# A change to a kernel

A Trainium2 kernel in Tile. Each change is traced through the code before it is run; then its result is given, and at the end why.

## The inputs

From the reference program:

~~~python
D_MODEL = 1024
BATCH = 1
SEQ = 512
DEPTH = 1
N_META = 16
GDN_HEADS = 8
GDN_DK = 128
GDN_DV = 128
CONV_WIDTH = 4
CHUNK = 64
ATT_HEADS = 8
ATT_KV_HEADS = 2
ATT_HD = 128
ATT_GROUP = ATT_HEADS // ATT_KV_HEADS
IDX_HEADS = 8
IDX_HD = 64
TOPK_MAX = 256
Q_BLOCK = 128
ROPE_THETA = 10000.0
D_FF = 4 * D_MODEL
EPS = 1e-6
GDN_QK_W = GDN_HEADS * GDN_DK
GDN_V_W = GDN_HEADS * GDN_DV
ATT_Q_W = ATT_HEADS * ATT_HD
ATT_KV_W = ATT_KV_HEADS * ATT_HD
SPLITS = (GDN_QK_W, GDN_QK_W, GDN_V_W, GDN_V_W, GDN_HEADS, GDN_HEADS,
          ATT_Q_W, ATT_KV_W, ATT_KV_W, IDX_HEADS * IDX_HD, IDX_HD, IDX_HEADS,
          D_MODEL, D_MODEL)
N_IN = sum(SPLITS)
kernel_name = "hybrid_gdn_dsa_gated_block"
_drawn_inputs = setup_inputs
def setup_inputs(seed: int = 0) -> dict:
    key = jax.random.key(seed)
    ks = jax.random.split(key, 20)
    f32 = jnp.float32
    def nrm(k, shape, scale):
        return jax.random.normal(k, shape, f32) * scale
    def gain(k, shape):
        return 1.0 + 0.02 * jax.random.normal(k, shape, f32)
    dt = jnp.exp(jax.random.uniform(ks[5], (DEPTH, GDN_HEADS), f32, math.log(1e-3), math.log(1e-1)))
    return {
        "x": jax.random.normal(ks[0], (BATCH, SEQ, D_MODEL), f32),
        "meta_tokens": nrm(ks[1], (N_META, D_MODEL), 1.0),
        "pre_mix_norm": gain(ks[2], (DEPTH, D_MODEL)),
        "w_in": nrm(ks[3], (DEPTH, D_MODEL, N_IN), D_MODEL ** -0.5),
        "conv_w": nrm(ks[4], (DEPTH, CONV_WIDTH, 2 * GDN_QK_W + GDN_V_W), CONV_WIDTH ** -0.5),
        "a_log": jnp.log(jax.random.uniform(ks[6], (DEPTH, GDN_HEADS), f32, 1.0, 16.0)),
        "dt_bias": jnp.log(jnp.expm1(dt)),
        "gdn_norm": gain(ks[7], (DEPTH, GDN_DV)),
        "w_branch_gdn": nrm(ks[8], (DEPTH, GDN_V_W, D_MODEL), GDN_V_W ** -0.5),
        "w_branch_dsa": nrm(ks[9], (DEPTH, ATT_Q_W, D_MODEL), ATT_Q_W ** -0.5),
        "w_out": nrm(ks[10], (DEPTH, D_MODEL, D_MODEL), D_MODEL ** -0.5),
        "post_mix_norm": gain(ks[11], (DEPTH, D_MODEL)),
        "pre_mlp_norm": gain(ks[12], (DEPTH, D_MODEL)),
        "w_up": nrm(ks[13], (DEPTH, D_MODEL, D_FF), D_MODEL ** -0.5),
        "w_down": nrm(ks[14], (DEPTH, D_FF, D_MODEL), D_FF ** -0.5),
        "post_mlp_norm": gain(ks[15], (DEPTH, D_MODEL)),
    }
def setup_inputs(seed=0):
    import zlib
    import numpy as np
    out = dict(_drawn_inputs(seed))
    spreads = {}
    factors = {'gdn_norm': 3.797, 'post_mix_norm': 3.79, 'pre_mlp_norm': 13.824, 'post_mlp_norm': 17.705}
    for name, (base, spread) in spreads.items():
        noise = np.random.default_rng([zlib.crc32(name.encode()), seed]).standard_normal(out[name].shape)
        drawn = base * np.exp(spread * noise) if base else spread * noise
        out[name] = __import__('jax').numpy.asarray(drawn.astype(out[name].dtype))
    for name, factor in factors.items():
        out[name] = (out[name] * factor).astype(out[name].dtype)
    return out
~~~

## The kernel

This version passes the check below. Parts that the changes do not touch are left out, as marked.

~~~python
import math
from contextlib import ExitStack
import numpy as np
import concourse.bass as bass
import concourse.tile as tile
from concourse import mybir
from concourse._compat import with_exitstack
F32 = mybir.dt.float32
F32R = mybir.dt.float32r
I32 = mybir.dt.int32
AF = mybir.ActivationFunctionType
ALU = mybir.AluOpType
AX = mybir.AxisListType
PSUM = bass.MemoryType.PSUM
DRAM = bass.MemoryType.DRAM
P = 128
D = 1024
KT = D // P
NM = 16
L = 512
T = NM + L
HT = T // 2
NH = 8
NT = L // P
DFF = 4096
EPS = 1e-6
BIG = 1e30
TOPK = 128
IDX_H = 8
IDX_D = 64
S4 = {"a": 4 * T, "b": 4 * L}
@with_exitstack
def hybrid_block(ctx: ExitStack, tc: tile.TileContext, io: dict):
    nc = tc.nc
    V, S, G, TE = nc.vector, nc.scalar, nc.gpsimd, nc.tensor
    def pool(name, bufs=1, stack=ctx, **kw):
        return stack.enter_context(tc.tile_pool(name=name, bufs=bufs, **kw))
    def f(ap):
        return ap.bitcast(F32)
    cst = pool("cst")
    wp = pool("wp")
    wk = pool("wk")
    pp = pool("pp", bufs=3, space=PSUM)
    sp = pool("sp", bufs=5, space=PSUM)
    dr = pool("dr", space=DRAM)
    gctx = ExitStack()
    slots = pool("slots", stack=gctx)
    nctx = ExitStack()
    npool = pool("npool", stack=nctx, side="right")
    def ptile(name, p=None):
        return (p or pp).tile([P, 512], F32, tag="ps", name=name)
    def stile(name):
        return ptile(name, sp)
    def const(name, shape, dt=F32, tag=None):
        return cst.tile(shape, dt, tag=tag or name, name=name)
# ... lines 56 to 58 left out
    tri1 = wk.tile([P, 2, P], F32, tag="tb", name="tri1", bufs=2)
# ... lines 60 to 64 left out
    S.activation(const("act", [P, 1]), one, AF.Square)
    gT = const("gT", [P, KT])
    nc.sync.dma_start(gT, io["preT"])
    convw = const("convw", [P, 24, 4])
    nc.gpsimd.dma_start(convw, io["convT"])
# ... lines 70 to 73 left out
    def wload(src, n, name, spare=False):
        raw = wp.tile([P, 1024], F32, tag="raw", name=f"raw_{name}", bufs=2)
        nc.sync.dma_start(raw[:, :n], src)
        if spare:
            hi = wk.tile([P, 1024], F32R, tag="tb", name=f"hi_{name}", bufs=2)
            lo = cst.tile([P, 1024], F32R, tag="st", name=f"lo_{name}", bufs=2)
        else:
            hi, lo = (wp.tile([P, 1024], F32R, tag="hl", name=f"{x}_{name}", bufs=5) for x in ("hi", "lo"))
        S.copy(hi[:, :n], raw[:, :n])
        V.tensor_tensor(lo[:, :n], raw[:, :n], f(hi[:, :n]), ALU.subtract)
        return hi, lo
    def rsqrt(out, a, shape, tag):
        p, n = shape
        y, t, h = (wk.tile([P, 40], F32, tag=f"rs_{x}", name=f"{x}_{tag}")[:p, :n] for x in "yth")
# ... lines 88 to 92 left out
                V.scalar_tensor_tensor(t, y, y, h, ALU.mult, ALU.mult)
            else:
                V.tensor_tensor(t, y, y, ALU.mult)
                V.tensor_tensor(t, t, h, ALU.mult)
            V.scalar_tensor_tensor(out if it == 2 else y, t, 1.5, y, ALU.add, ALU.mult)
    def negabs(out, a):
        V.tensor_scalar(out.bitcast(I32), a.bitcast(I32), -(2**31), None, ALU.bitwise_or)
    def tokcols(t):
        return (0, NM) if t == 0 else (NM + (t - 1) * P, P)
    nhi = npool.tile([P, KT, T], F32R, name="nhi")
    nlo = npool.tile([P, KT, T], F32R, name="nlo")
    rb = const("rb", [P, T])
    sqs = wk.tile([P, T], F32, tag="ca", name="sqs", bufs=2)
    xr = slots.tile([P, KT, T], F32, tag="s1", name="xr")
    sq = [slots.tile([P, 4096], F32, tag=("s5", "s6")[x], name=f"sq{x}")[:, : 4 * T].rearrange("p (k t) -> p k t", t=T) for x in range(2)]
    for k in range(KT):
        nc.sync.dma_start(xr[:, k, :], io["hT"][:, k, :])
        if k == 0:
            w_misc = wload(io["w_misc"], 8 * 88, "misc")
        S.activation(nhi[:, k, :], xr[:, k, :], AF.Copy, scale=gT[:, k : k + 1])
        V.scalar_tensor_tensor(nlo[:, k, :], xr[:, k, :], gT[:, k : k + 1], f(nhi[:, k, :]), ALU.mult, ALU.subtract)
        if k in (0, 2, 4):
            G.tensor_tensor(sq[k // 4][:, k % 4, :], xr[:, k, :], xr[:, k, :], ALU.mult)
        else:
            S.activation(sq[k // 4][:, k % 4, :], xr[:, k, :], AF.Square)
        if k:
            V.tensor_tensor(sqs, sqs if k > 1 else sq[0][:, 0, :], sq[k // 4][:, k % 4, :], ALU.add)
    def token_scales():
        ssn = stile("ssn")
        rn_a = const("rn_a", [P, 5])
        rn = const("rn", [P, 5])
        V.memset(rn_a, 1.0)
        for t in range(5):
            c, n = tokcols(t)
            TE.matmul(ssn[:n, t : t + 1], sqs[:, c : c + n], one, start=True, stop=True)
        V.tensor_scalar(rn_a[:, 1:5], ssn[:, 1:5], 1.0 / D, EPS, ALU.mult, ALU.add)
        V.tensor_scalar(rn_a[:NM, 0:1], ssn[:NM, 0:1], 1.0 / D, EPS, ALU.mult, ALU.add)
        rsqrt(rn, rn_a, (P, 5), "n")
        def rows():
            pb, pc = stile("pb"), stile("pc")
            for t in range(5):
                c, n = tokcols(t)
                dg = wk.tile([P, P], F32, tag="cb", name=f"dg{t}", bufs=2)
                V.tensor_scalar(dg[:n, :n], ident[:n, :n], rn[:n, t : t + 1], None, ALU.mult)
                if t:
                    TE.matmul(pb[:, c - NM : c - NM + n], ones, dg, start=True, stop=True)
                else:
                    TE.matmul(pc[:, :n], ones[:n, :], dg[:n, :n], start=True, stop=True)
            S.copy(rb[:, :NM], pc[:, :NM])
            S.copy(rb[:, NM:], pb)
        return rn, rows
    marks, todo = [], []
    def later(keep=0, part=None):
        while len(todo) > keep:
            if part is None:
                todo.pop(0)()
            else:
                with tc.issue_after(marks[part].ins):
                    todo.pop(0)()
    def proj_a(w, name, moving=None, m=P, full=True):
        hi, lo = w
        mh, ml, base = moving if moving is not None else (nhi, nlo, 0 if full else NM)
        marks.clear()
        parts = [(ptile(f"pa_{name}_{i}"), c, HT) for i, c in enumerate((0, HT))] if full else [(ptile(f"pa_{name}"), 0, L)]
        for pt, c, n in parts:
            for k in range(KT):
                ws, ms = slice(k * m, (k + 1) * m), slice(base + c, base + c + n)
                TE.matmul(pt[:m, :n], hi[:, ws], mh[:, k, ms], start=(k == 0), stop=False)
                TE.matmul(pt[:m, :n], hi[:, ws], ml[:, k, ms], start=False, stop=False)
                mark = TE.matmul(pt[:m, :n], lo[:, ws], mh[:, k, ms], start=False, stop=(k == KT - 1))
                if k == KT - 1:
                    marks.append(mark)
        return parts
    misc = const("misc", [96, T])
    G.memset(misc[64:96, :], 0.0)
    for pt, c, n in proj_a(w_misc, "misc", m=88):
        S.copy(misc[:88, c : c + n], pt[:88, :n])
    scp = stile("scp")
    for t in range(1, 5):
        c, n = tokcols(t)
        TE.transpose(scp[:, (t - 1) * 32 : t * 32], misc[64:96, c : c + n], ident[64:96, 64:96])
    TE.transpose(scp[:NM, 128:160], misc[64:96, 0:NM], ident[64:96, 64:96])
    sc = const("sc", [P, 5, 32])
    G.memset(sc[:, 0, :], 0.0)
    rn, scale_rows = token_scales()
    rn3 = rn.rearrange("p (a o) -> p a o", o=1)
    V.tensor_tensor(sc[:, 1:5, :], scp[:, 0:128].rearrange("p (a b) -> p a b", b=32), rn3[:, 1:5].to_broadcast([P, 4, 32]), ALU.mult)
    V.tensor_scalar(sc[:NM, 0, :], scp[:NM, 128:160], rn[:NM, 0:1], None, ALU.mult)
    scale_rows()
    def small(name, n=5):
        return const(name, [P, n, NH])
    beta, gg, t1, t2, t3 = (small(x) for x in ("beta", "gg", "t1", "t2", "t3"))
    S.activation(t1, sc[:, :, 0:8], AF.Tanh, scale=0.5)
# ... lines 186 to 196 left out
    V.scalar_tensor_tensor(t3, t3, 1.0, t1, ALU.add, ALU.mult)
    V.tensor_scalar(gg, gg, 0.0, None, ALU.max)
    V.scalar_tensor_tensor(gg, t3, 2.0, gg, ALU.mult, ALU.add)
    ea = const("ea", [P, NH])
# ... lines 201 to 215 left out
    S.activation(egl, gl, AF.Exp)
    V.tensor_tensor(kts, gl, gc, ALU.subtract)
    last_exp = S.activation(kts, kts, AF.Exp)
    gtp = stile("gtp")
    TE.transpose(gtp[:32, 0:P], gc[:, 1:5, :].rearrange("p a b -> p (a b)"), ident)
    TE.transpose(gtp[:NH, P : P + NM], gc[:NM, 0, :], ident[:NM, :NM])
    gts = wk.tile([32, P + NM], F32, tag="cb", name="gts", bufs=2)
    V.tensor_copy(gts[:, 0:P], gtp[:32, 0:P])
    V.tensor_copy(gts[:NH, P : P + NM], gtp[:NH, P : P + NM])
    gcd = dr.tile([32, P], F32, name="gcd")
    gcdm = dr.tile([NH, NM], F32, name="gcdm")
    G.dma_start(gcd, gts[:, 0:P])
    G.dma_start(gcdm, gts[:NH, P : P + NM])
    E = slots.tile([P, 32, P], F32, tag="s2", name="E")
    for h in range(NH):
        G.dma_start(E[:, 4 * h : 4 * h + 4, :], gcd.rearrange("(o j h) c -> h o j c", o=1, h=NH)[h].broadcast_to([P, NT, P]))
    zsp = cst.tile([P, 1024], F32, tag="st", name="zsp", bufs=2)[:NM]
    Em, Lmm = (zsp[:, o : o + P].rearrange("p (h s) -> p h s", s=NM) for o in (768, 896))
    G.dma_start(Em, gcdm.rearrange("(o a) b -> o a b", o=1).broadcast_to([NM, NH, NM]))
    V.tensor_tensor(Em, Em, gc[:NM, 0, :].rearrange("p (h o) -> p h o", o=1).to_broadcast([NM, NH, NM]), ALU.subtract)
    negabs(Em, Em)
    def decay_abs(h):
        e = E[:, 4 * h : 4 * h + 4, :]
        V.tensor_tensor(e, e, gc[:, 1:5, h : h + 1].to_broadcast([P, NT, P]), ALU.subtract)
        negabs(e, e)
    silu = []
    def conv(g, c0, parts_of, out, name, wide=False):
        if wide:
            both = wk.tile([P, 2, T], F32, tag="tb", name=f"cb_{name}", bufs=2)
            cv, y = both[:, 0, :], both[:, 1, : T - c0]
        else:
            cv = wk.tile([P, T], F32, tag="cv", name=f"cv_{name}", bufs=2)
            y = wk.tile([P, T], F32, tag="y", name=f"cy_{name}", bufs=2)[:, : T - c0]
        for pt, c, n in parts_of:
            S.copy(cv[:, c : c + n], pt[:, :n])
        V.tensor_tensor(cv, cv, rb, ALU.mult)
        S.activation(y, cv[:, c0:], AF.Copy, scale=convw[:, g, 3:4])
        for s in range(1, 4):
            o = max(c0, s)
            V.scalar_tensor_tensor(y[:, o - c0 :], cv[:, o - s : T - s], convw[:, g, 3 - s : 4 - s], y[:, o - c0 :], ALU.mult, ALU.add)
        with tc.issue_after(last_exp.ins):
            silu.append(S.activation(y if out is None else out, y, AF.Silu))
        return y
    kT = slots.tile([P, NH, T], F32, tag="s1", name="kT")
    ssk = const("ssk", [P, 2, 5, 4])
    G.memset(ssk[:, :, 0, :], 1.0)
    rk = const("rk", [P, 2, 5, 4])
    a1, a2, a3 = (small(x) for x in ("a1", "a2", "a3"))
    LD = 4 * (32 * P + 32)
    ld = [dr.tile([16, LD], F32, name=f"ld{x}") for x in range(2)]
    lam = slots.tile([P, 4096], F32, tag="s6", name="lam")
    lhs = slots.tile([P, 32, P], F32, tag="s3", name="lhs")
    lt = lam[:, 0:1024].rearrange("p (r s) -> p r s", s=32)
    XL = lam[:, 1024:3072].rearrange("p (i c) -> p i c", c=64)
    L1 = lam[:, 3072:4096].rearrange("p (i c) -> p i c", c=32)
    def keys(h):
        w = wload(io["w_k"][h], 1024, f"k{h}")
        parts = proj_a(w, f"k{h}")
        later(1, 0)
        sq = conv(8 + h, 0, parts, kT[:, h, :], f"k{h}", wide=h % 4 > 1)
        S.activation(sq, kT[:, h, :], AF.Square)
        todo.append(lambda: key_norms(h, sq))
    def key_norms(h, sq):
        ps = stile(f"kss{h}")
        for t in range(5):
            c, n = tokcols(t)
            TE.matmul(ps[:n, t : t + 1], sq[:, c : c + n], one, start=True, stop=True)
        x = h // 4
        S.copy(ssk[:, x, 1:5, h % 4], ps[:, 1:5])
        S.copy(ssk[:NM, x, 0, h % 4 : h % 4 + 1], ps[:NM, 0:1])
    def products(x):
        nonlocal last_exp
        h0 = 4 * x
        if x == 0:
            with tc.issue_after(silu[-1].ins):
# ... lines 291 to 300 left out
        for h in range(h0, h0 + 4):
            gp = stile(f"gp{h}")
            for j in range(NT):
                kt = kT[:, h, NM + j * P : NM + (j + 1) * P]
                TE.matmul(gp[:, j * P : (j + 1) * P], kt, kt, start=True, stop=True)
            for j in range(NT):
# ... lines 307 to 321 left out
    def products_lead():
        gpm = stile("gpm")
        for h in range(NH):
            TE.matmul(gpm[:NM, h * NM : (h + 1) * NM], kT[:, h, 0:NM], kT[:, h, 0:NM], start=True, stop=True)
        for h in range(NH):
            V.scalar_tensor_tensor(Lmm[:, h, :], gpm[:NM, h * NM : (h + 1) * NM], a1[:NM, 0, h : h + 1], Em[:, h, :], ALU.mult, ALU.mult)
    xd = dr.tile([32, 4, 32, 32], F32, name="xd")
    yd = dr.tile([32, 4, 32, 32], F32, name="yd")
    lm_ = dr.tile([NH, NM, NM], F32, name="lm_")
    ym_ = dr.tile([NH, NM, NM], F32, name="ym_")
    def substitute(nlane, n, lt, x, tmp):
        G.memset(x, 0.0)
        G.memset(x.rearrange("p a b -> p (a b)")[:, 0 : n * n : n + 1], 1.0)
        for s in range(n - 1):
            a, b = n - 1 - s, s + 1
            tv = tmp[:, : a * b].rearrange("p (a b) -> p a b", b=b)
            V.tensor_tensor(tv, lt[:, s + 1 :, s : s + 1].to_broadcast([nlane, a, b]), x[:, s : s + 1, :b].to_broadcast([nlane, a, b]), ALU.mult)
            V.tensor_tensor(x[:, s + 1 :, :b], x[:, s + 1 :, :b], tv, ALU.subtract)
            yield
        V.tensor_copy(tmp.rearrange("p (a b) -> p a b", b=n), x.rearrange("p a b -> p b a"))
    Ym = const("Ym", [NM, NH, NM])
    Y = [slots.tile([P, S4[x]], F32, tag=f"s4{x}", name=f"Y{x}")[:, :2048].rearrange("p (i c) -> p i c", c=P) for x in "ab"]
    def inverse():
        lx, ltmp = (wk.tile([P, 1024], F32, tag="tb", name=f"sub{x}", bufs=2) for x in range(2))
# ... lines 346 to 366 left out
    def advance(n):
        for _ in range(n):
            next(inv, None)
    vb = slots.tile([P, 32, P], F32, tag="s5", name="vb")
    vbm = cst.tile([NM, NH, P], F32, tag="st", name="vbm", bufs=2)
    for h in range(NH):
        w = wload(io["w_v"][h], 1024, f"v{h}")
        parts = proj_a(w, f"v{h}")
        later(1, 0)
        vT = conv(16 + h, 0, parts, None, f"v{h}")
        if h == 1:
            products(1)
# ... lines 379 to 382 left out
        def value_rows(h=h, vT=vT):
            ps, pm = stile(f"vtp{h}"), stile(f"vtm{h}")
            for j in range(NT):
                TE.transpose(ps[:, j * P : (j + 1) * P], vT[:, NM + j * P : NM + (j + 1) * P], ident)
            TE.transpose(pm[:NM, 0:P], vT[:, 0:NM], ident)
            for j in range(NT):
                S.mul(vb[:, 4 * h + j, :], ps[:, j * P : (j + 1) * P], a2[:, 1 + j, h : h + 1])
            S.mul(vbm[:, h, :], pm[:NM, 0:P], a2[:NM, 0, h : h + 1])
        todo.append(value_rows)
    qT = slots.tile([P, NH, L], F32, tag="s3", name="qT")
    ssq = const("ssq", [P, NT, NH])
    for h in range(NH):
        w = wload(io["w_q"][h], 1024, f"q{h}")
        q = qT[:, h, :]
        parts = proj_a(w, f"q{h}")
        later(1, 0)
        sq = conv(h, NM, parts, q, f"q{h}")
        S.activation(sq, q, AF.Square)
        def scores(h=h, q=q, sq=sq):
            ps = stile(f"qss{h}")
            for j in range(NT):
                TE.matmul(ps[:, j : j + 1], sq[:, j * P : (j + 1) * P], one, start=True, stop=True)
            S.copy(ssq[:, :, h], ps[:, 0:NT])
            pa = stile(f"qk{h}")
            for j in range(NT):
                c = j * P
                TE.matmul(pa[:, c : c + P], kT[:, h, NM + c : NM + c + P], q[:, c : c + P], start=True, stop=True)
            e = E[:, 4 * h : 4 * h + 4, :]
            V.tensor_tensor(e, pa.rearrange("p (j c) -> p j c", c=P), e, ALU.mult)
        todo.append(scores)
        advance(5)
    later()
    rq, rqq = small("rq", NT), small("rqq", NT)
    advance(60)
# ... lines 417 to 420 left out
    def rows_part(pt, pairs, lhs, t, cs, first=True, last=True):
        for i, (c, (hi, lo)) in enumerate(pairs):
            for kk in range(2):
                lh, ll = lhs(2 * c + kk, t)
                whi, wlo = (a.rearrange("p (k d) -> p k d", k=2)[:, kk, cs] for a in (hi, lo))
                beg, end = first and i + kk == 0, last and i == len(pairs) - 1 and kk == 1
                TE.matmul(pt, lh, whi, start=beg, stop=False)
                TE.matmul(pt, lh, wlo, start=False, stop=False)
                TE.matmul(pt, ll, whi, start=False, stop=end)
    def proj_half(src, name, lhs, evac):
        pts = [stile(f"{name}{t}") for t in range(4)]
        for c in range(4):
            w = wload(src[c], 1024, f"{name}{c}")
            for t in range(NT):
                rows_part(pts[t], [(c, w)], lhs, t, slice(0, 512), c == 0, c == 3)
        for t in range(NT):
            evac(pts[t], t)
    def proj_rows(src, name, lhs, evac, done, more=lambda t: None, tail=0):
        proj_half(src[0], f"{name}a", lhs, lambda pt, t: evac(pt, t, 0, 512, 0))
        ws = [(c, wload(src[1, c], 1024, f"{name}b{c}", spare=c < 2)) for c in range(4)]
        for t in range(NT):
            cuts = (512, 1024) if t < NT - 1 or not tail else (512, 768, 1024)
            for i in range(len(cuts) - 1):
                n = cuts[i + 1] - cuts[i]
                pt = ptile(f"{name}b{t}{i}")[:, :n]
                rows_part(pt, ws, lhs, t, slice(cuts[i] - 512, cuts[i + 1] - 512))
                evac(pt, t, cuts[i], n, 1 + i)
            done(t, len(cuts))
            if t:
                more(t - 1)
# ... lines 451 to 453 left out
    zn = slots.tile([P, NT, D], F32, tag="s6", name="zn")
    def z_products():
        for hf in range(4):
            ws = [wload(io["w_z"][hf, c], 1024, f"z{hf}{c}") for c in range(2)]
            for t in range(NT):
                pt = ptile(f"pb_z{hf}{t}")[:, :256]
                ts = slice(NM + t * P, NM + (t + 1) * P)
                for k in range(KT):
                    whi, wlo = (a[:, (k % 4) * 256 : (k % 4) * 256 + 256] for a in ws[k // 4])
                    TE.matmul(pt, nhi[:, k, ts], whi, start=(k == 0), stop=False)
                    TE.matmul(pt, nhi[:, k, ts], wlo, start=False, stop=False)
                    mm = TE.matmul(pt, nlo[:, k, ts], whi, start=False, stop=(k == KT - 1))
                    if k % (KT // 2) == KT // 2 - 1 and k < KT - 1:
                        yield mm
                zg = wk.tile([P, T], F32, tag=("y", "cv")[t % 2], name=f"zg{hf}{t}", bufs=2)[:, :256]
# ... lines 469 to 476 left out
    def fill(n):
        nonlocal filled
        for _ in range(n):
            filled = next(zgen, filled)
    def behind():
        return tc.issue_after(filled.ins) if filled is not None else ExitStack()
    fill(5)
    Mt = wk.tile([P, 1024], F32, tag="tb", name="Mt", bufs=2)
    for half in range(2):
        pm, py = stile(f"pm{half}"), stile(f"py{half}")
# ... lines 487 to 493 left out
        for q in range(2):
            r1 = slice(64 * q, 64 * q + 32)
            S.copy(Mt[r1, half * 512 : half * 512 + 512], pm[r1, :])
        with behind():
            for q in range(2):
# ... lines 499 to 507 left out
    for qd in range(4):
        pm, py = stile(f"pm2{qd}"), stile(f"py2{qd}")
        M2 = wk.tile([64, 512], F32, tag="tb", name=f"M2{qd}", bufs=2)
        with behind():
            for i in range(8):
                e = qd * 8 + i
                TE.matmul(pm[:64, 64 * i : 64 * i + 64], XL[64:128, e, :], Y[e // 16][64:128, e % 16, 64:128], start=True, stop=True)
        S.copy(M2[:, :512], pm[:64, :])
        fill(1 if qd < 3 else 0)
        with behind():
# ... lines 518 to 522 left out
    def ktok(cols, n, col, h0, name):
        ps = stile(f"ktp{name}")
        for i in range(4):
            TE.transpose(ps[:n, i * P : (i + 1) * P], kT[:, h0 + i, cols], ident)
        kt = wk.tile([P, 512], F32, tag="cc", name=f"kt{name}", bufs=2)[:n].rearrange("p (a b) -> p a b", b=P)
        V.tensor_tensor(kt, ps[:n].rearrange("p (a b) -> p a b", b=P), kts[:n, col, h0 : h0 + 4].rearrange("p (a o) -> p a o", o=1).to_broadcast([n, 4, P]), ALU.mult)
        return kt
    def hs(i):
        return slice(i * P, (i + 1) * P)
    def recurrence():
        st = cst.tile([P, NH, P], F32, tag="st", name="st_m", bufs=2)
        grp = (0, 4)
        kt = [ktok(slice(0, NM), NM, 0, h0, f"m{h0}") for h0 in grp]
        for a, h0 in enumerate(grp):
# ... lines 537 to 539 left out
            wsb = wk.tile([P, 512], F32, tag="cb", name=f"wm{h0}", bufs=2)[:NM]
# ... lines 541 to 544 left out
        for j in range(NT):
            last = j == NT - 1
            c = slice(NM + j * P, NM + (j + 1) * P)
            st2 = None if last else cst.tile([P, NH, P], F32, tag="st", name=f"st_{j}", bufs=2)
            sso = wk.tile([P, NH], F32, tag="sso", name=f"sso{j}", bufs=2)
            osb = wk.tile([P, NH, P], F32, tag="tb", name=f"osb{j}", bufs=2)
# ... lines 551 to 555 left out
            for h0 in grp:
                R[h0] = wk.tile([P, 512], F32, tag="ca", name=f"R{j}{h0}", bufs=2)
# ... lines 558 to 560 left out
            for h0 in grp:
# ... lines 562 to 564 left out
                wsb[h0] = wk.tile([P, 512], F32, tag="cb", name=f"w{j}{h0}", bufs=2)
# ... lines 566 to 593 left out
            ro = wk.tile([P, NH], F32, tag="ro", name=f"ro{j}", bufs=2)
# ... lines 595 to 599 left out
    with tc.high_priority(offset=600):
        recurrence()
    def split(hi, lo, src):
        S.copy(hi, src)
        V.tensor_tensor(lo, src, f(hi), ALU.subtract)
    def rope_tables(name):
        tb = wk.tile([P, 2, T], F32, tag="tb", name=f"tb_{name}", bufs=2)
        nc.sync.dma_start(tb, io[name])
        for i in range(2):
            V.tensor_tensor(tb[:, i, :], tb[:, i, :], rb, ALU.mult)
        return tb
    def rope(parts, tb, half, base, out, name, np_=P):
        for pt, c, n in parts:
            u = wk.tile([P, T], F32, tag="y", name=f"ru_{name}{c}", bufs=2)
            b = base + c
            for s in range(0, np_, half):
                d = s ^ half
                S.copy(u[d : d + half, :n], pt[s : s + half, :n])
            V.tensor_tensor(u[:np_, :n], u[:np_, :n], tb[:np_, 1, b : b + n], ALU.mult)
            o = out[:np_, c : c + n]
            V.tensor_tensor(o, pt[:np_, :n], tb[:np_, 0, b : b + n], ALU.mult)
            V.tensor_tensor(o, o, u[:np_, :n], ALU.add)
    tbi = rope_tables("rope_i")
    ik = cst.tile([P, 2, T], F32R, tag="st", name="ik", bufs=2)
    ikr = wk.tile([P, T], F32, tag="cv", name="ikr", bufs=2)
# ... lines 625 to 629 left out
    iq = slots.tile([P, 8, L], F32R, tag="s1", name="iq")
    def index_queries(m):
        w = wload(io["w_iq"][m], 1024, f"iq{m}")
        r = wk.tile([P, T], F32, tag="cv", name=f"iqr{m}", bufs=2)[:, :L]
        rope(proj_a(w, f"iq{m}", full=False), tbi, 32, NM, r, f"iq{m}")
        for x in range(2):
            a, b = slice(64 * x, 64 * x + 64), slice(64 - 64 * x, 128 - 64 * x)
            S.copy(iq[a, 2 * m + x, :], r[a])
            V.tensor_tensor(iq[b, 2 * m + x, :], r[a], f(iq[a, 2 * m + x, :]), ALU.subtract)
# ... lines 639 to 642 left out
    ak = slots.tile([P, S4["a"]], F32R, tag="s4a", name="ak").rearrange("p (x g t) -> p x g t", x=2, g=2)
    mask = slots.tile([P, S4["b"]], F32, tag="s4b", name="mask")[:, : sum(nks)]
    def index_scores(i):
        nk = nks[i]
        parts = [(0, nk)] if nk <= 512 else [(0, nk // 2), (nk // 2, nk // 2)]
        acc = mask[:, offs[i] : offs[i] + nk]
        for h in range(IDX_H):
            rows = slice(64 * (h % 2), 64 * (h % 2) + 64)
            qs = slice(i * P, (i + 1) * P)
            r = wk.tile([P, T], F32, tag="ca", name=f"ir{i}{h}", bufs=2)[:, :nk]
# ... lines 653 to 663 left out
    def gate(wname, m, out):
        w = wload(io[wname][m], 1024, f"{wname}{m}")
        ((pt, _, _),) = proj_a(w, f"{wname}{m}", full=False)
        V.tensor_tensor(out, pt, rb[:, NM:], ALU.mult)
        S.activation(out, out, AF.Tanh, scale=0.5)
    yhi = slots.tile([P, NH, L], F32R, tag="s3", name="yhi")
    ylo = slots.tile([P, NH, L], F32R, tag="s2", name="ylo")
    mg = slots.tile([P, KT, L], F32, tag="s5", name="mg")
    def gdn_rows():
        for h in range(NH):
            ps = stile(f"yt{h}")
            for j in range(NT):
                TE.transpose(ps[:, j * P : (j + 1) * P], zn[:, j, h * P : (h + 1) * P], ident)
            split(yhi[:, h, :], ylo[:, h, :], ps)
    def gate_a(m):
        gate("w_ga", m, mg[:, m, :])
    def branch_a(m):
        w = wload(io["w_bg"][m], 1024, f"bg{m}")
        ((pt, _, _),) = proj_a(w, f"bg{m}", moving=(yhi, ylo, 0), full=False)
        V.scalar_tensor_tensor(mg[:, m, :], mg[:, m, :], 1.0, pt, ALU.add, ALU.mult)
# ... lines 684 to 687 left out
    av = [cst.tile([P, 5, 256], F32R, tag="st", name=f"av{x}", bufs=2) for x in range(2)]
    V.memset(misc, 0.0)
    S.copy(av[0][0:96, 4, :], misc[:, 0:256])
    for g in range(2):
        w = wload(io["w_ak"][g], 1024, f"ak{g}")
        r = wk.tile([P, T], F32, tag="cv", name=f"akr{g}", bufs=2)
        rope(proj_a(w, f"ak{g}"), tba, 64, 0, r, f"ak{g}")
        split(ak[:, 0, g, :], ak[:, 1, g, :], r)
    for g in range(2):
        w = wload(io["w_av"][g], 1024, f"av{g}")
        vT = wk.tile([P, T], F32, tag="cv", name=f"avT{g}", bufs=2)
        for pt, c, n in proj_a(w, f"av{g}"):
            V.tensor_tensor(vT[:, c : c + n], pt[:, :n], rb[:, c : c + n], ALU.mult)
        ps, pm = stile(f"avp{g}"), stile(f"avm{g}")
# ... lines 702 to 710 left out
    def queries(g, r_):
        if r_ == 0:
            aq.append(slots.tile([P, 2, 4, L], F32R, tag=("s6", "s3")[g], name=f"aq{g}"))
        w = wload(io["w_aq"][4 * g + r_], 1024, f"aq{g}{r_}")
        query_done(g, r_, proj_a(w, f"aq{g}{r_}", full=False))
    def query_done(g, r_, parts):
        a = aq[g]
        r = wk.tile([P, T], F32, tag="cv", name=f"aqr{g}{r_}", bufs=2)[:, :L]
        rope(parts, tba, 64, NM, r, f"aq{g}{r_}")
        split(a[:, 0, r_, :], a[:, 1, r_, :], r)
    for r_ in range(4):
        queries(0, r_)
    for i in range(NT):
        nk = nks[i]
        mk = mask[:, offs[i] : offs[i] + nk]
        m8 = wk.tile([P, 8], F32, tag="m8", name=f"m8{i}", bufs=2)
        if i == 0:
            rev = wk.tile([P, 512], F32, tag="cc", name="rev", bufs=2)[:, :nk]
# ... lines 729 to 741 left out
    lms = slots.tile([P, 2, 4, T], F32, tag="s1", name="lms")
    scale = float(P) ** -0.5
    pm3 = [wk.tile([P, 512], F32R, tag="cc", name=f"pm3{x}", bufs=2)[0:96, :] for x in range(2)]
    for x in range(2):
        S.copy(pm3[x], misc[:, 0:512])
    sgb = slots.tile([P, KT, L], F32, tag="s2", name="sgb")
    aq.append(slots.tile([P, 2, 4, L], F32R, tag="s3", name="aq1"))
    def dense_products():
        for x in range(12):
            src = io["w_aq"][4 + x] if x < 4 else io["w_gb"][x - 4]
            hi, lo = wload(src, 1024, f"dense{x}")
            pt = ptile(f"pa_dense{x}")
            for k in range(KT):
                ws = slice(k * P, (k + 1) * P)
                TE.matmul(pt, hi[:, ws], nhi[:, k, NM:], start=(k == 0), stop=False)
                TE.matmul(pt, hi[:, ws], nlo[:, k, NM:], start=False, stop=False)
                mm = TE.matmul(pt, lo[:, ws], nhi[:, k, NM:], start=False, stop=(k == KT - 1))
                if k % 2 == 1 and k < KT - 1:
                    yield mm
            if x < 4:
# ... lines 762 to 768 left out
    def dense_piece():
        nonlocal passed
        passed = next(dense, passed)
    def after_piece():
        return tc.issue_after(passed.ins) if passed is not None else ExitStack()
    def softmax(g, i):
        nk = nks[i]
        parts = [(0, nk)] if nk <= 512 else [(0, nk // 2), (nk // 2, nk // 2)]
        qs = slice(i * P, (i + 1) * P)
        a = aq[g]
        lm = lms[:, i % 2, :, :nk]
        mx = wk.tile([P, 3, 4], F32, tag="mx", name=f"mx{i}{g}", bufs=2)
        for r_ in range(4):
            with after_piece():
                init = -3.0e38
                for pi, (o, n) in enumerate(parts):
                    ps = stile(f"as{i}{g}{r_}{o}")
                    TE.matmul(ps[:, :n], a[:, 0, r_, qs], ak[:, 0, g, o : o + n], start=True, stop=False)
# ... lines 787 to 789 left out
                    V.tensor_tensor_reduce(
                        out=lm[:, r_, o : o + n], in0=ps[:, :n], in1=mask[:, offs[i] + o : offs[i] + o + n],
                        scale=1.0, scalar=init, op0=ALU.add, op1=ALU.max, accum_out=m_,
                    )
                    init = m_
            if r_ % 2:
                dense_piece()
        nm, sm, rs = (wk.tile([P, 4], F32, tag=x, name=f"{x}{i}{g}", bufs=2) for x in ("nm", "sm", "rs"))
        V.tensor_scalar(nm, mx[:, len(parts) - 1, :], -scale, None, ALU.mult)
        for r_ in range(4):
            S.activation(lm[:, r_, :], lm[:, r_, :], AF.Exp, bias=nm[:, r_ : r_ + 1], scale=scale, accum_out=sm[:, r_ : r_ + 1])
        V.reciprocal(rs, sm)
        for r_ in range(4):
            V.tensor_scalar(lm[:, r_, :], lm[:, r_, :], rs[:, r_ : r_ + 1], None, ALU.mult)
        return lm
    def weigh(g, po, t, ph, pl):
        gs = slice(g * P, (g + 1) * P)
        if pl is None:
            TE.matmul(po, av[0][0:96, 4, gs], ph, start=False, stop=True)
        else:
            TE.matmul(po, av[0][:, t, gs], ph, start=(t == 0), stop=False)
            TE.matmul(po, av[0][:, t, gs], pl, start=False, stop=False)
            TE.matmul(po, av[1][:, t, gs], ph, start=False, stop=False)
    def values(g, i, lm):
# ... lines 814 to 816 left out
        held = []
        for t in range(i + 2):
            c, n = (NM + t * P, P) if t <= i else (0, NM)
            ps = stile(f"apt{i}{g}{t}")
            with after_piece():
                for r_ in range(4):
                    TE.transpose(ps[:n, r_ * P : (r_ + 1) * P], lm[:, r_, c : c + n], ident)
                if len(held) == 2:
                    weigh(g, po, *held.pop(0))
            dense_piece()
            if n == NM:
                pm = pm3[i % 2]
                S.copy(pm[0:NM], ps[:NM])
                S.copy(pm[64 : 64 + NM], ps[:NM])
                V.tensor_tensor(pm[32 : 32 + NM], ps[:NM], f(pm[0:NM]), ALU.subtract)
                held.append((t, pm, None))
            else:
                ph = wk.tile([P, 512], F32R, tag="ca", name=f"ph{i}{g}{t}", bufs=2)
                pl = wk.tile([P, 512], F32R, tag="cb", name=f"pl{i}{g}{t}", bufs=2)
                split(ph, pl, ps)
                held.append((t, ph, pl))
        while held:
            with after_piece():
                weigh(g, po, *held.pop(0))
        split(a[:, 0, :, qs], a[:, 1, :, qs], po.rearrange("p (a b) -> p a b", b=P))
    for _ in range(2):
# ... lines 843 to 851 left out
    for _ in dense:
# ... lines 853 to 856 left out
    mhi = slots.tile([P, KT, L], F32R, tag="s1", name="mhi")
    mlo_ = [slots.tile([P, S4[x]], F32R, tag=f"s4{x}", name=f"mlo{x}")[:, :2048].rearrange("p (k t) -> p k t", t=L) for x in "ab"]
    mlo = [mlo_[k // 4][:, k % 4, :] for k in range(KT)]
    for m in range(KT):
        w = wload(io["w_bd"][m], 1024, f"bd{m}")
        hi, lo = w
        pt = ptile(f"bd{m}")
        for k in range(KT):
            oh, ol = (aq[k // 4][:, x, k % 4, :] for x in range(2))
            ws = slice(k * P, (k + 1) * P)
            TE.matmul(pt, hi[:, ws], oh, start=(k == 0), stop=False)
            TE.matmul(pt, hi[:, ws], ol, start=False, stop=False)
            TE.matmul(pt, lo[:, ws], oh, start=False, stop=(k == KT - 1))
        tm = wk.tile([P, T], F32, tag="y", name=f"tm{m}", bufs=2)[:, :L]
        V.scalar_tensor_tensor(tm, sgb[:, m, :], 1.0, pt, ALU.add, ALU.mult)
        V.tensor_tensor(tm, tm, mg[:, m, :], ALU.add)
        split(mhi[:, m, :], mlo[m], tm)
    h2 = slots.tile([P, NT, D], F32, tag="s3", name="h2")
    n2h = mp.tile([P, KT, L], F32R, name="n2h")
    n2l = mp.tile([P, KT, L], F32R, name="n2l")
    gx = slots.tile([P, 4, D], F32, tag="s5", name="gx")
    gpost = gx[:, 0, :]
    G.dma_start(gpost, io["post_mix_norm"].broadcast_to([P, D]))
    gmT = const("gmT", [P, KT])
    G.dma_start(gmT, io["pre_mlpT"])
    rmlp = const("rmlp", [P, NT])
    rmd = const("rmd", [P, NT])
    xs = slots.tile([P, NT, D], F32, tag="s6", name="xs")
    nc.sync.dma_start(xs, io["x"].rearrange("(t p) d -> p t d", p=P))
    ss2 = const("ss2", [P, NT, 4])
    last_n2 = None
    def rms(out, a, t, sc_, name):
        v = wk.tile([P, 1], F32, tag="rv", name=f"rv_{name}", bufs=2)
        if a.shape[-1] > 1:
            V.reduce_sum(v, a, axis=AX.X)
            a = v
        V.tensor_scalar(v, a, sc_, EPS, ALU.mult, ALU.add)
        rsqrt(out, v, (P, 1), name)
    def mix_done(t, n):
        r1 = wk.tile([P, 1], F32, tag="r1", name=f"r1{t}", bufs=2)
        rms(r1, ss2[:, t, :n], t, 0.25 / D, f"mix{t}")
        V.tensor_scalar(r1, r1, 0.5, None, ALU.mult)
        for b in range(2):
            x = slice(512 * b, 512 * b + 512)
            V.scalar_tensor_tensor(h2[:, t, x], h2[:, t, x], r1, xs[:, t, x], ALU.mult, ALU.add)
    def mix_more(t):
        nonlocal last_n2
        ts = slice(t * P, (t + 1) * P)
        for b in range(2):
            ps = stile(f"n2t{t}{b}")
            for k in range(4):
                kk = 4 * b + k
                TE.transpose(ps[:, k * P : (k + 1) * P], h2[:, t, kk * P : (kk + 1) * P], ident)
            for k in range(4):
                kk = 4 * b + k
                last_n2 = S.activation(n2h[:, kk, ts], ps[:, k * P : (k + 1) * P], AF.Copy, scale=gmT[:, kk : kk + 1])
                V.scalar_tensor_tensor(n2l[:, kk, ts], ps[:, k * P : (k + 1) * P], gmT[:, kk : kk + 1], f(n2h[:, kk, ts]), ALU.mult, ALU.subtract)
    def mlp_scale(t):
        s1 = wk.tile([P, 1], F32, tag="s1", name=f"s1{t}", bufs=2)
        S.activation(gx[:, 2 + t % 2, :], h2[:, t, :], AF.Square, accum_out=s1)
        rms(rmlp[:, t : t + 1], s1, t, 1.0 / D, f"n2{t}")
        V.tensor_tensor(rmlp[:, t : t + 1], rmlp[:, t : t + 1], rmlp[:, t : t + 1], ALU.mult)
        V.tensor_scalar(rmd[:, t : t + 1], rmlp[:, t : t + 1], rmlp[:, t : t + 1], 1.0 / D, ALU.mult, ALU.mult)
    def o_evac(pt, t, c0, n, i):
        cs = slice(c0, c0 + n)
        V.tensor_tensor(h2[:, t, cs], pt, gpost[:, cs], ALU.mult)
        jk = wk.tile([P, T], F32, tag="ca", name=f"jk{i}{t}", bufs=2)[:, :n]
        S.activation(jk, pt, AF.Square, accum_out=ss2[:, t, i : i + 1])
# ... lines 925 to 928 left out
    gfin = [wk.tile([P, 512], F32, tag="cc", name=f"gfin{x}", bufs=2) for x in range(2)]
    for x in range(2):
        G.dma_start(gfin[x], io["post_mlp_norm"][:, 512 * x : 512 * x + 512].broadcast_to([P, 512]))
    acc_ = [slots.tile([P, S4[x]], F32, tag=f"s4{x}", name=f"macc{x}")[:, :2048].rearrange("p (t d) -> p t d", d=D) for x in "ab"]
    acc = [acc_[t // 2][:, t % 2, :] for t in range(NT)]
    ss3 = const("ss3", [P, NT, 4])
    NG = DFF // 1024
    us = {}
    def up_tile(g, i, w, c0, n):
        uh, ul = us[g]
        nm = f"up{g}{i}{c0}"
        hi, lo = w
        pt = ptile(nm)[:, :n]
        ms = slice(c0, c0 + n)
        for k in range(KT):
            ws = slice(k * P, (k + 1) * P)
            TE.matmul(pt, hi[:, ws], n2h[:, k, ms], start=(k == 0), stop=False)
            TE.matmul(pt, hi[:, ws], n2l[:, k, ms], start=False, stop=False)
            TE.matmul(pt, lo[:, ws], n2h[:, k, ms], start=False, stop=(k == KT - 1))
        r = wk.tile([P, T], F32, tag="cv", name=f"r{nm}", bufs=2)[:, :n]
        S.activation(r, pt, AF.Relu)
        u = wk.tile([P, T], F32, tag="y", name=f"u{nm}", bufs=2)[:, :n]
        V.tensor_tensor(u, r, r, ALU.mult)
        split(uh[:, i, ms], ul[:, i, ms], u)
    def up(g):
        uh = slots.tile([P, 8, L], F32R, tag=("s2", "s6")[g % 2], name=f"uh{g}")
        ul = slots.tile([P, 8, L], F32R, tag=("s1", "s5")[g % 2], name=f"ul{g}")
        us[g] = (uh, ul)
        first = 4 if g == 0 else 0
        ws = [wload(io["w_up"][8 * g + i], 1024, f"up{g}{i}", spare=i % 2 == 1) for i in range(first)]
        for c0 in (0, 256):
            for i in range(first):
                up_tile(g, i, ws[i], c0, 256)
        for i in range(first, 8):
            up_tile(g, i, wload(io["w_up"][8 * g + i], 1024, f"up{g}{i}"), 0, L)
    def down(g):
        uh, ul = us[g]
        last = g == NG - 1
        def d_evac(pt, t, c0, n, i):
            cs = slice(c0, c0 + n)
            a = acc[t][:, cs]
            if g == 0:
                S.copy(a, pt)
            else:
                V.tensor_tensor(a, a, pt, ALU.add)
            if last:
                jk = wk.tile([P, T], F32, tag="ca", name=f"jd{i}{t}", bufs=2)[:, :n]
                if c0 + n == D and t == NT - 1:
                    V.tensor_tensor_reduce(out=jk, in0=a, in1=a, scale=1.0, scalar=0.0, op0=ALU.mult, op1=ALU.add, accum_out=ss3[:, t, i : i + 1])
                else:
                    S.activation(jk, a, AF.Square, accum_out=ss3[:, t, i : i + 1])
                G.tensor_tensor(a, a, gfin[c0 // 512][:, c0 % 512 : c0 % 512 + n], ALU.mult)
        def out(t, n):
            r3 = wk.tile([P, 1], F32, tag="r1", name=f"r3{t}", bufs=2)
            rms(r3, ss3[:, t, :n], t, rmd[:, t : t + 1], f"fin{t}")
            V.tensor_tensor(r3, r3, rmlp[:, t : t + 1], ALU.mult)
            for x in (slice(0, 512), slice(512, 1024)) if t < NT - 1 else (slice(0, 512), slice(512, 768), slice(768, 1024)):
                o = acc[t][:, x]
                V.scalar_tensor_tensor(o, o, r3, h2[:, t, x], ALU.mult, ALU.add)
                nc.sync.dma_start(io["out"][t * P : (t + 1) * P, x], o)
        def lhs(k, t):
            return uh[:, k, t * P : (t + 1) * P], ul[:, k, t * P : (t + 1) * P]
        if last:
            proj_rows(io["w_down"][g], f"d{g}", lhs, d_evac, out, tail=1)
# ... lines 993 to 1001 left out
    gctx.close()
def layout(x, meta_tokens, pre_mix_norm, w_in, conv_w, a_log, dt_bias, gdn_norm, w_branch_gdn, w_branch_dsa, w_out,
           post_mix_norm, pre_mlp_norm, w_up, w_down, post_mlp_norm):
    def cols(w, c0, n, width=P):
        k = w.shape[0] // P
        a = np.asarray(w)[:, c0 : c0 + n * width].reshape(k, P, n, width)
        return a.transpose(2, 1, 0, 3).reshape(n, P, k * width)
    w = np.asarray(w_in)[0]
    h = np.concatenate([np.asarray(meta_tokens), np.asarray(x)[0]], axis=0)
    o = {
        "hT": h.T.reshape(KT, P, T).transpose(1, 0, 2),
        "x": np.asarray(x)[0],
        "preT": np.asarray(pre_mix_norm)[0].reshape(KT, P).T,
        "convT": np.asarray(conv_w)[0].reshape(4, 24, P).transpose(2, 1, 0),
        "a_log": a_log, "dt_bias": dt_bias,
        "w_q": cols(w, 0, 8), "w_k": cols(w, 1024, 8), "w_v": cols(w, 2048, 8),
        "w_misc": cols(np.concatenate([w[:, 6160:6224], w[:, 4096:4112], w[:, 6224:6232]], axis=1), 0, 1, 88)[0],
    }
    def quarters(w):
        a = np.asarray(w).reshape(2, 4, P, 4, 256)
        return a.transpose(3, 0, 2, 1, 4).reshape(4, 2, P, 1024)
    def rows(w):
        a = np.asarray(w).reshape(-1, 4, 2, P, 2, 512)
        return a.transpose(0, 4, 1, 3, 2, 5).reshape(-1, 2, 4, P, 1024)
    def table(dim):
        e = (-(np.arange(0, dim, 2, dtype=np.float32)) / np.float32(dim)).astype(np.float64)
        inv = (10000.0**e).astype(np.float32)
        ang = np.arange(T, dtype=np.float32)[None, :] * inv[:, None]
        c, s = np.cos(ang), np.sin(ang)
        r = P // dim
        return np.stack([np.tile(np.concatenate([c, c]), (r, 1)), np.tile(np.concatenate([-s, s]), (r, 1))], axis=1).astype(np.float32)
    o.update({
        "rope_a": table(128), "rope_i": table(64),
        "gdn_norm": gdn_norm, "post_mix_norm": post_mix_norm, "pre_mlpT": np.asarray(pre_mlp_norm)[0].reshape(KT, P).T, "post_mlp_norm": post_mlp_norm,
        "w_z": quarters(w[:, 3072:4096]), "w_aq": cols(w, 4112, 8), "w_ak": cols(w, 5136, 2), "w_av": cols(w, 5392, 2),
        "w_iq": cols(w, 5648, 4), "w_ga": cols(w, 6232, 8), "w_gb": cols(w, 7256, 8),
        "w_bg": cols(np.asarray(w_branch_gdn)[0], 0, 8), "w_bd": cols(np.asarray(w_branch_dsa)[0], 0, 8),
        "w_out": rows(np.asarray(w_out)[0])[0], "w_up": cols(np.asarray(w_up)[0], 0, 32),
        "w_down": rows(np.asarray(w_down)[0]),
    })
    return {k: np.ascontiguousarray(v) for k, v in o.items()}
OUT = "out"
def kernel(**inputs):
    import concourse.bacc as bacc
    from concourse.bass_utils import run_bass_kernel_spmd
    arrays = layout(**inputs)
    nc = bacc.Bacc("TRN2", target_bir_lowering=False, num_devices=1)
    io = {k: nc.dram_tensor(k, a.shape, mybir.dt.from_np(a.dtype), kind="ExternalInput").ap() for k, a in arrays.items()}
    io[OUT] = nc.dram_tensor(OUT, (L, D), F32, kind="ExternalOutput").ap()
    with tile.TileContext(nc) as tc:
        hybrid_block(tc, io)
    r = run_bass_kernel_spmd(nc, [arrays], core_ids=[0])
    return r.results[0][OUT].reshape(1, L, D)
~~~

## The check

Each version is built for the chip and then run in the instruction-level simulator with its race detector on. The run must end, and the outputs must be finite and agree with the reference within bounds. A version can fail by a data race, a semaphore race, a deadlock, NaN or inf, wrong values, a read of memory that it has not written, or a refusal by the build. The simulator fills memory that was never written with NaN and refuses most reads of bytes that still belong to an earlier tile. Tile gives a tile its slot at its first write; tiles of one tag take their slots in the order in which the code first writes them, while other ready work may be reordered; a deadlock over slots is found when the kernel is built.

## Change 1, to the kernel above

~~~diff
--- before.py
+++ after.py
@@ -28,6 +28,8 @@
 TOPK = 128
 IDX_H = 8
 IDX_D = 64
+NHEAD = 3
+WHEAD = 88 + P * NHEAD
 S4 = {"a": 4 * T, "b": 4 * L}
 @with_exitstack
 def hybrid_block(ctx: ExitStack, tc: tile.TileContext, io: dict):
@@ -105,10 +107,13 @@
     sqs = wk.tile([P, T], F32, tag="ca", name="sqs", bufs=2)
     xr = slots.tile([P, KT, T], F32, tag="s1", name="xr")
     sq = [slots.tile([P, 4096], F32, tag=("s5", "s6")[x], name=f"sq{x}")[:, : 4 * T].rearrange("p (k t) -> p k t", t=T) for x in range(2)]
+    heads = [(0, 88)] + [(88 + P * i, P) for i in range(NHEAD)]
+    hps = [[ptile(f"hd{i}{x}", sp if i < 2 or i + x == 3 else pp) for x in range(2)] for i in range(len(heads))]
+    hw = None
     for k in range(KT):
         nc.sync.dma_start(xr[:, k, :], io["hT"][:, k, :])
-        if k == 0:
-            w_misc = wload(io["w_misc"], 8 * 88, "misc")
+        if k % 2 == 0:
+            hw = wload(io["w_head"][k // 2], 2 * WHEAD, f"head{k}")
         S.activation(nhi[:, k, :], xr[:, k, :], AF.Copy, scale=gT[:, k : k + 1])
         V.scalar_tensor_tensor(nlo[:, k, :], xr[:, k, :], gT[:, k : k + 1], f(nhi[:, k, :]), ALU.mult, ALU.subtract)
         if k in (0, 2, 4):
@@ -117,6 +122,13 @@
             S.activation(sq[k // 4][:, k % 4, :], xr[:, k, :], AF.Square)
         if k:
             V.tensor_tensor(sqs, sqs if k > 1 else sq[0][:, 0, :], sq[k // 4][:, k % 4, :], ALU.add)
+        for (o, m), pts in zip(heads, hps):
+            ws = slice(k % 2 * WHEAD + o, k % 2 * WHEAD + o + m)
+            for x in range(2):
+                ms = slice(x * HT, x * HT + HT)
+                TE.matmul(pts[x][:m, :HT], hw[0][:, ws], nhi[:, k, ms], start=(k == 0), stop=False)
+                TE.matmul(pts[x][:m, :HT], hw[0][:, ws], nlo[:, k, ms], start=False, stop=False)
+                TE.matmul(pts[x][:m, :HT], hw[1][:, ws], nhi[:, k, ms], start=False, stop=(k == KT - 1))
     def token_scales():
         ssn = stile("ssn")
         rn_a = const("rn_a", [P, 5])
@@ -165,7 +177,7 @@
         return parts
     misc = const("misc", [96, T])
     G.memset(misc[64:96, :], 0.0)
-    for pt, c, n in proj_a(w_misc, "misc", m=88):
+    for pt, c, n in [(hps[0][x], x * HT, HT) for x in range(2)]:
         S.copy(misc[:88, c : c + n], pt[:88, :n])
     scp = stile("scp")
     for t in range(1, 5):
@@ -269,9 +281,11 @@
     XL = lam[:, 1024:3072].rearrange("p (i c) -> p i c", c=64)
     L1 = lam[:, 3072:4096].rearrange("p (i c) -> p i c", c=32)
     def keys(h):
-        w = wload(io["w_k"][h], 1024, f"k{h}")
-        parts = proj_a(w, f"k{h}")
-        later(1, 0)
+        if h < NHEAD:
+            parts = [(hps[1 + h][x], x * HT, HT) for x in range(2)]
+        else:
+            parts = proj_a(wload(io["w_k"][h - NHEAD], 1024, f"k{h}"), f"k{h}")
+            later(1, 0)
         sq = conv(8 + h, 0, parts, kT[:, h, :], f"k{h}", wide=h % 4 > 1)
         S.activation(sq, kT[:, h, :], AF.Square)
         todo.append(lambda: key_norms(h, sq))
@@ -1014,8 +1028,8 @@
         "preT": np.asarray(pre_mix_norm)[0].reshape(KT, P).T,
         "convT": np.asarray(conv_w)[0].reshape(4, 24, P).transpose(2, 1, 0),
         "a_log": a_log, "dt_bias": dt_bias,
-        "w_q": cols(w, 0, 8), "w_k": cols(w, 1024, 8), "w_v": cols(w, 2048, 8),
-        "w_misc": cols(np.concatenate([w[:, 6160:6224], w[:, 4096:4112], w[:, 6224:6232]], axis=1), 0, 1, 88)[0],
+        "w_q": cols(w, 0, 8), "w_k": cols(w, 1024 + NHEAD * P, 8 - NHEAD), "w_v": cols(w, 2048, 8),
+        "w_head": cols(np.concatenate([w[:, 6160:6224], w[:, 4096:4112], w[:, 6224:6232], w[:, 1024 : 1024 + NHEAD * P]], axis=1), 0, 1, WHEAD)[0].reshape(P, 4, 2 * WHEAD).transpose(1, 0, 2),
     }
     def quarters(w):
         a = np.asarray(w).reshape(2, 4, P, 4, 256)
~~~

### Trace

1. The hunks, in order.
 - Constants: `NHEAD = 3`, `WHEAD = 88 + P * NHEAD` = 88 + 384 = 472.
 - Before the `k` loop: `heads` has four entries and `hps` has eight PSUM tiles of tag `ps`, split between `sp` (5 slots) and `pp` (3 slots).
 - In the `k` loop: one `wload` of 944 columns at k = 0, 2, 4, 6, replacing the single misc load. It uses tags `raw` (2 slots) and `hl` (5 slots).
 - End of each trip: 4 heads x 2 halves x 3 matmuls into `hps`.
 - `misc` is evacuated from `hps[0]` instead of from `proj_a`.
 - `keys(h)` takes `hps[1 + h]` for h < 3, without `later(1, 0)`; other h load `io["w_k"][h - NHEAD]`.
 - `layout`: `w_k` shrinks to 5 blocks, and `w_head` replaces `w_misc`.

2. Layout shapes. `cols(..., 0, 1, WHEAD)[0]` has shape (128, 8 * 472) = (128, 3776). `.reshape(P, 4, 2 * WHEAD).transpose(1, 0, 2)` gives (4, 128, 944). Index `k // 2` runs from 0 to 3. The concatenated width is 64 + 16 + 8 + 384 = 472, as needed. `w_k` starts at column 1024 + 384 and holds heads 3 to 7, which `h - NHEAD` reads as 0 to 4. Shapes and columns agree.

3. Does the load fit its tile? `raw` has 1024 columns and n = 944. For k odd, head 3, the slice is 472 + 344 to 472 + 472 = 944, which is the last written column. No matmul reads past what `S.copy(hi[:, :n], ...)` and the subtraction into `lo` wrote.

4. Accumulation. Each `hps` tile is a separate 2 KiB bank, and its output is 264 fp32 = 1056 bytes. `start=(k == 0)` stands only on the first of 24 matmuls, and `stop` only on the last. The Trainium skill's PSUM page says that a first matmul clears the bits of its whole bank on the written quadrants. Interleaved groups would harm each other if two lay in one bank, but here each has its own. The interleaving itself is sound, provided that all eight tiles can be live at once.

5. Are they able to be live at once? The rule is `sp if i < 2 or i + x == 3 else pp`, with i from 0 to 3 and x from 0 to 1:
 - i = 0: x = 0 and x = 1 go to `sp` (2 so far).
 - i = 1: x = 0 and x = 1 go to `sp` (4).
 - i = 2: x = 0 has sum 2 and goes to `pp`; x = 1 has sum 3 and goes to `sp` (5).
 - i = 3: x = 0 has sum 3 and goes to `sp` (6); x = 1 has sum 4 and goes to `pp`.
 The totals are 6 in `sp` and 2 in `pp`. The pools are `pool("pp", bufs=3, ...)` and `pool("sp", bufs=5, ...)`. One `sp` tile has no slot, while one `pp` slot lies idle. `ptile` gives every one the tag `ps` in the pool passed, so a tile cannot move from one pool to the other.

6. Does the sixth tile, `hd30`, merely wait a while? Its first write is the matmul at k = 0 with `start=True`. The `sp` tiles written before it, in code order, are `hd00`, `hd01`, `hd10`, `hd11`, `hd21`. Each of them is accumulated until k = 7 and read only afterwards: `hd00` and `hd01` by `S.copy(misc[:88, c : c + n], pt[:88, :n])`, the key tiles by `conv`. No slot is given back before some tile of these five has had its k = 7 matmul. In program order that matmul stands behind the blocked one.

7. Can reordering rescue it? Tile may issue other ready work, so the matmuls of `hd00` at k = 1, 2, 3 could run ahead of `hd30`. The question is whether `hd00` can reach k = 7 with `hd30` stuck. It needs the weights of k = 4 to 7, loaded by
 `hi, lo = (wp.tile([P, 1024], F32R, tag="hl", ..., bufs=5) ...)`.
 - `head0` hi and lo take slots 1 and 2. They are still to be read by `hd30` at k = 0 and 1, so they are not released.
 - `head2` hi and lo take slots 3 and 4. `hd30` also reads them at k = 2 and 3, behind its own blocked k = 0 writes to the same bank.
 - `head4` hi takes slot 5. `head4` lo finds none.
 At k = 4 the third matmul, `TE.matmul(pts[x][:m, :HT], hw[1][:, ws], nhi[:, k, ms], ...)`, reads that `lo`. So no tile of the five passes k = 4 completely, `hd00` never reaches k = 7, and no `sp` slot is freed.

8. The circle is therefore closed: `hd30`'s slot waits for `hd00`'s (or a sibling's) evacuation; that waits for k = 7 matmuls; those wait for `head4` lo; that waits for `head0` or `head2` to be released; that waits for `hd30`'s matmuls. `spare` is false in these loads, so the `tb` and `st` buffers do not come in. No reordering of ready work opens it, since every link is data or a slot.

9. Could an earlier tile in `sp` or a later one change this? Whatever the left-out lines 56 to 64 put there could only take slots away. `ssn`, `scp` and `pb` come after the loop in code order and are first written later.

10. Other places. In `keys`, h = 0, 1, 2 append `key_norms` without draining. Norms 0 and 1 hold the two `y` slots, norm 2 a `tb` slot (`wide` for h % 4 > 1). At h = 3, `later(1, 0)` runs norms 0 and 1 after `proj_a` has filled `marks`, so `marks[0]` exists there. The lines that call `keys` are left out and nothing is guessed about them; nothing printed fails here.

11. The operands are ordinary: F32R operands in SBUF, fp32 PSUM output, M of 88 or 128, N of 264. `misc` reads only the 88 partitions that the first head's matmuls write. No rule on operands is broken.

12. Weighing. The loads, shapes and accumulation flags hold. The pool assignment does not: six tiles that must be live together have five slots in `sp`, and the five `hl` slots keep reordering from finishing any of them first. This is certain on every schedule and is met while the schedule is made, before any value is computed. The build's slot check should report a deadlock. A refusal for space is less apt, since the pools themselves still fit; it is a cycle of waits over slots.

Verdict before the run: it deadlocks (chance of passing: 3 in 100).

### Result

The version deadlocked.

~~~text
DeadlockException: Deadlock detected!
Tile hd30_111 (needed by I-141, InstMatmult from kernel.py::129) is waiting for a slot of tag 'ps' of pool 'sp' (bufs=5); all of that tag's slots are held by hd00_105, hd01_106, hd10_107, hd11_108, hd21_110.
Tile lo_head4_244 (needed by I-246, InstTensorTensor from kernel.py::85) is waiting for a slot of tag 'hl' of pool 'wp' (bufs=5); all of that tag's slots are held by hi_head0_116, hi_head2_179, hi_head4_243, lo_head0_117, lo_head2_180.
Tile raw_k3_541 (needed by I-542, InstDMACopy from kernel.py::78) is waiting for a slot of tag 'raw' of pool 'wp' (bufs=2); all of that tag's slots are held by raw_head4_241, raw_head6_305.
If the tiles on a line above must be live at the same time, raise bufs= for their tag or give some of them another tag.
  line 1065, in kernel: with tile.TileContext(nc) as tc:
~~~

## Trying a fix

Step 5 found it: `hd30` is the sixth tile for `sp` (`bufs=5`), and the message's five holders are step 6's. The `hl` line is step 7's. All eight banks are pooled already, so `hd21` must move to the idle `pp` slot.

~~~diff
--- before.py
+++ after.py
@@ -109,5 +109,5 @@
     sq = [slots.tile([P, 4096], F32, tag=("s5", "s6")[x], name=f"sq{x}")[:, : 4 * T].rearrange("p (k t) -> p k t", t=T) for x in range(2)]
     heads = [(0, 88)] + [(88 + P * i, P) for i in range(NHEAD)]
-    hps = [[ptile(f"hd{i}{x}", sp if i < 2 or i + x == 3 else pp) for x in range(2)] for i in range(len(heads))]
+    hps = [[ptile(f"hd{i}{x}", sp if i < 2 or i + x == 2 else pp) for x in range(2)] for i in range(len(heads))]
     hw = None
     for k in range(KT):
~~~

Now `sp` holds `hd00`, `hd01`, `hd10`, `hd11`, `hd20`, and `pp` holds `hd21`, `hd30`, `hd31`: five and three. Every k = 0 write has a slot, so head weights are released in turn. Afterwards `scp` and `ssn` wait only for the `misc` copies, and `pa_k3` for the copies in `conv`. The main risk is a second wait in left-out lines that call `keys`, or in the `tb` slot for head 2; both look likely to clear. Chance of passing: 88 in 100.

The patched version passed the check.

The run confirms that five and three are enough; the patched version was not run on a chip. The patch cures the fault for the check and undoes no line of the change, but leaves `pp` no idle slot in the loop. "`hd21` must move" is too strong: moving `hd30` alone, not run, also counts five and three. The patch moves `hd21` and `hd30` to `pp` and `hd20` to `sp`. "wait only for the `misc` copies" holds for slots; `ssn` also reads `sqs`. The risk named in unprinted callers of `keys` was a guess.

## Why change 1 failed

The deciding rule, as the message and the code show it: a tile holds a slot of its own pool until its last access is done, and an idle slot of another pool does not help. Before the change, `proj_a` opened at most two `pp` tiles for a projection and finished each accumulation without waiting for a further PSUM slot, so every slot came free in turn.

On a chip. The build stops while the instructions are being ordered, so no program exists and nothing reaches a chip.

The trace in hindsight. Step 5 decided it, by counting the condition by hand, and steps 6 to 8 closed the escape by reordering; the message bears both out. Recounted: 472 and 944 columns, 24 matmuls per tile, 1056 bytes.

Step 10 leaned on the unprinted callers of `keys`, and the first build stopped before the pending norms could take a PSUM slot. The patched version passed with that code unchanged, which agrees with step 10 but does not test it alone.

To carry over. When a change keeps several PSUM accumulators open across one loop, evaluate the pool-choosing condition for every index and compare the count for each tag of each pool with that tag's `bufs`, not the total with eight banks; then check whether the slots of the operands let any accumulator finish and be read while one is blocked.
